# Feed-forward weight split: the low part of each unit's second slot is made by the scalar engine and an accumulating DMA instead of the vector engine

A Trainium2 kernel in raw Bass, reviewed for correctness before it was run.

## The reference

~~~python
import jax, jax.numpy as jnp
from jax import lax
import numpy as np
D_MODEL = 1024
BATCH = 1
SEQ = 512
DEPTH = 1
DEC_BATCH = 8
DEC_SEQ = 4
PAST_LEN = 4096
PAGE_SIZE = 128
D_CONV = D_MODEL
CONV_WIDTH = 31
CONV_BUF = CONV_WIDTH - 1
M_HEADS = 4
D_M = 2 * D_MODEL
DV = D_M // M_HEADS
DK = DV // 2
D_QK = M_HEADS * DK
D_FF = 4 * D_MODEL
CHUNK = 128
EPS = 1e-6
FGATE_BIAS_INIT = 3.0
IN_SIZES = (D_CONV, D_CONV, D_QK, D_QK, D_M, D_M, M_HEADS, M_HEADS, D_MODEL, D_MODEL)
D_IN = sum(IN_SIZES)
kernel_name = "conformer_mlstm_gated_hybrid_step"
def rmsnorm(x, g):
    xf = x.astype(jnp.float32)
    y = xf * lax.rsqrt(jnp.mean(xf * xf, axis=-1, keepdims=True) + EPS)
    return (y * g.astype(jnp.float32)).astype(x.dtype)
def layernorm(x, g, b):
    xf = x.astype(jnp.float32)
    mu = jnp.mean(xf, axis=-1, keepdims=True)
    xc = xf - mu
    y = xc * lax.rsqrt(jnp.mean(xc * xc, axis=-1, keepdims=True) + EPS)
    return (y * g.astype(jnp.float32) + b.astype(jnp.float32)).astype(x.dtype)
def split_in(proj):
    idx = []
    acc = 0
    for s in IN_SIZES[:-1]:
        acc += s
        idx.append(acc)
    return jnp.split(proj, idx, axis=-1)
def mlstm_scan(q, k, v, ig, lf, C0, n0, m0):
    B, T = q.shape[0], q.shape[1]
    L = min(CHUNK, T)
    NC = T // L
    mask = jnp.tril(jnp.ones((L, L), dtype=bool))
    def chunks(a):
        return jnp.moveaxis(a.reshape((B, NC, L) + a.shape[2:]), 1, 0)
    def step(carry, xs):
        C, n, m = carry
        qc, kc, vc, ic, fc = xs
        b = jnp.cumsum(fc, axis=1)
        D = b[:, :, None, :] - b[:, None, :, :] + ic[:, None, :, :]
        D = jnp.where(mask[None, :, :, None], D, -jnp.inf)
        inter = b + m[:, None, :]
        m_t = jnp.maximum(inter, jnp.max(D, axis=2))
        w_intra = jnp.exp(D - m_t[:, :, None, :])
        w_inter = jnp.exp(inter - m_t)
        s = jnp.einsum('bthk,bshk->btsh', qc, kc) * w_intra
        num = jnp.einsum('btsh,bshv->bthv', s, vc) + w_inter[..., None] * jnp.einsum('bhvk,bthk->bthv', C, qc)
        den = jnp.sum(s, axis=2) + w_inter * jnp.einsum('bhk,bthk->bth', n, qc)
        h = num / jnp.maximum(jnp.abs(den), jnp.exp(-m_t))[..., None]
        bL = b[:, -1]
        dL = bL[:, None, :] - b + ic
        m_new = jnp.maximum(bL + m, jnp.max(dL, axis=1))
        wk = jnp.exp(dL - m_new[:, None, :])
        dec = jnp.exp(bL + m - m_new)
        C_new = dec[..., None, None] * C + jnp.einsum('bsh,bshv,bshk->bhvk', wk, vc, kc)
        n_new = dec[..., None] * n + jnp.einsum('bsh,bshk->bhk', wk, kc)
        return (C_new, n_new, m_new), h
    (C, n, m), h = lax.scan(step, (C0, n0, m0),
                            (chunks(q), chunks(k), chunks(v), chunks(ig), chunks(lf)))
    h = jnp.moveaxis(h, 0, 1).reshape(B, T, M_HEADS, DV)
    return h, C, n, m
def trunk_layer(x, conv_buf, C0, n0, m0, g_pre_mix, w_in, b_in, w_dw, b_dw, g_cln, b_cln,
                w_conv_out, g_mh, w_m_out, w_o, g_post_mix, g_pre_ff, w_ff1, b_ff1, w_ff2, b_ff2,
                g_post_ff):
    B, T, _ = x.shape
    f32 = jnp.float32
    h = rmsnorm(x, g_pre_mix)
    proj = jnp.einsum('btd,de->bte', h, w_in) + b_in
    u_a, u_g, q, k, v, o, ig, fg, gate_conv, gate_m = split_in(proj)
    u = u_a * jax.nn.sigmoid(u_g)
    full = jnp.concatenate([conv_buf.astype(u.dtype), u], axis=1)
    c = lax.conv_general_dilated(full, w_dw[:, None, :], window_strides=(1,), padding='VALID',
                                 dimension_numbers=('NWC', 'WIO', 'NWC'),
                                 feature_group_count=D_CONV) + b_dw
    c = jax.nn.silu(layernorm(c, g_cln, b_cln))
    y_conv = jnp.einsum('btc,cd->btd', c, w_conv_out)
    new_buf = full[:, -CONV_BUF:]
    qh = q.reshape(B, T, M_HEADS, DK).astype(f32) * (DK ** -0.5)
    kh = k.reshape(B, T, M_HEADS, DK).astype(f32)
    vh = v.reshape(B, T, M_HEADS, DV).astype(f32)
    hm, C, n, m = mlstm_scan(qh, kh, vh, ig.astype(f32), jax.nn.log_sigmoid(fg.astype(f32)),
                             C0.astype(f32), n0.astype(f32), m0.astype(f32))
    hm = hm * lax.rsqrt(jnp.mean(hm * hm, axis=-1, keepdims=True) + EPS) \
        * g_mh.reshape(M_HEADS, DV).astype(f32)
    hm = hm.reshape(B, T, D_M).astype(x.dtype) * jax.nn.sigmoid(o)
    y_m = jnp.einsum('btm,md->btd', hm, w_m_out)
    mix = jax.nn.sigmoid(gate_conv) * y_conv + jax.nn.sigmoid(gate_m) * y_m
    x = x + rmsnorm(jnp.einsum('btd,de->bte', mix, w_o), g_post_mix)
    hf = rmsnorm(x, g_pre_ff)
    ff = jnp.einsum('btf,fd->btd', jnp.square(jax.nn.relu(jnp.einsum('btd,df->btf', hf, w_ff1) + b_ff1)), w_ff2) + b_ff2
    x = x + rmsnorm(ff, g_post_ff)
    return x, new_buf, C, n, m
def setup_inputs(seed: int = 0) -> dict:
    key = jax.random.key(seed)
    ks = jax.random.split(key, 32)
    nrm = jax.random.normal
    f32 = jnp.float32
    x_prompt = nrm(ks[0], (BATCH, SEQ, D_MODEL), f32)
    x_sample = nrm(ks[1], (DEC_BATCH, DEC_SEQ, D_MODEL), f32)
    state_conv = nrm(ks[2], (DEPTH, DEC_BATCH, CONV_BUF, D_CONV), f32)
    state_C = 0.1 * nrm(ks[3], (DEPTH, DEC_BATCH, M_HEADS, DV, DK), f32)
    state_n = 0.5 * nrm(ks[4], (DEPTH, DEC_BATCH, M_HEADS, DK), f32)
    state_m = nrm(ks[5], (DEPTH, DEC_BATCH, M_HEADS), f32)
    def gain(k, n):
        return 1.0 + 0.05 * nrm(k, (DEPTH, n), f32)
    f_start = sum(IN_SIZES[:7])
    b_in = 0.02 * nrm(ks[8], (DEPTH, D_IN), f32)
    b_in = b_in.at[:, f_start:f_start + M_HEADS].add(FGATE_BIAS_INIT)
    return {
        "x_prompt": x_prompt,
        "x_sample": x_sample,
        "state_conv": state_conv,
        "state_C": state_C,
        "state_n": state_n,
        "state_m": state_m,
        "g_pre_mix": gain(ks[6], D_MODEL),
        "w_in": nrm(ks[7], (DEPTH, D_MODEL, D_IN), f32) * D_MODEL ** -0.5,
        "b_in": b_in,
        "w_dw": nrm(ks[9], (DEPTH, CONV_WIDTH, D_CONV), f32) * CONV_WIDTH ** -0.5,
        "b_dw": 0.02 * nrm(ks[10], (DEPTH, D_CONV), f32),
        "g_cln": gain(ks[11], D_CONV),
        "b_cln": 0.02 * nrm(ks[12], (DEPTH, D_CONV), f32),
        "w_conv_out": nrm(ks[13], (DEPTH, D_CONV, D_MODEL), f32) * D_CONV ** -0.5,
        "g_mh": gain(ks[14], D_M),
        "w_m_out": nrm(ks[15], (DEPTH, D_M, D_MODEL), f32) * D_M ** -0.5,
        "w_o": nrm(ks[16], (DEPTH, D_MODEL, D_MODEL), f32) * D_MODEL ** -0.5,
        "g_post_mix": gain(ks[17], D_MODEL),
        "g_pre_ff": gain(ks[18], D_MODEL),
        "w_ff1": nrm(ks[19], (DEPTH, D_MODEL, D_FF), f32) * D_MODEL ** -0.5,
        "b_ff1": 0.02 * nrm(ks[20], (DEPTH, D_FF), f32),
        "w_ff2": nrm(ks[21], (DEPTH, D_FF, D_MODEL), f32) * D_FF ** -0.5,
        "b_ff2": 0.02 * nrm(ks[22], (DEPTH, D_MODEL), f32),
        "g_post_ff": gain(ks[23], D_MODEL),
    }
def reference(x_prompt, x_sample, state_conv, state_C, state_n, state_m,
              g_pre_mix, w_in, b_in, w_dw, b_dw, g_cln, b_cln, w_conv_out, g_mh, w_m_out,
              w_o, g_post_mix, g_pre_ff, w_ff1, b_ff1, w_ff2, b_ff2, g_post_ff):
    f32 = jnp.float32
    Bp = x_prompt.shape[0]
    yp, ys = x_prompt, x_sample
    cp_l, Cp_l, np_l, mp_l = [], [], [], []
    cs_l, Cs_l, ns_l, ms_l = [], [], [], []
    for d in range(DEPTH):
        prm = (g_pre_mix[d], w_in[d], b_in[d], w_dw[d], b_dw[d], g_cln[d], b_cln[d],
               w_conv_out[d], g_mh[d], w_m_out[d], w_o[d], g_post_mix[d], g_pre_ff[d],
               w_ff1[d], b_ff1[d], w_ff2[d], b_ff2[d], g_post_ff[d])
        buf0 = jnp.zeros((Bp, CONV_BUF, D_CONV), x_prompt.dtype)
        C0 = jnp.zeros((Bp, M_HEADS, DV, DK), f32)
        n0 = jnp.zeros((Bp, M_HEADS, DK), f32)
        m0 = jnp.zeros((Bp, M_HEADS), f32)
        yp, bp, Cp, npn, mp = trunk_layer(yp, buf0, C0, n0, m0, *prm)
        cp_l.append(bp); Cp_l.append(Cp); np_l.append(npn); mp_l.append(mp)
        ys, bs, Cs, nsn, ms = trunk_layer(ys, state_conv[d], state_C[d], state_n[d], state_m[d], *prm)
        cs_l.append(bs.astype(state_conv.dtype)); Cs_l.append(Cs.astype(state_C.dtype))
        ns_l.append(nsn.astype(state_n.dtype)); ms_l.append(ms.astype(state_m.dtype))
    return (yp, ys,
            jnp.stack(cp_l), jnp.stack(Cp_l), jnp.stack(np_l), jnp.stack(mp_l),
            jnp.stack(cs_l), jnp.stack(Cs_l), jnp.stack(ns_l), jnp.stack(ms_l))
_drawn_inputs = setup_inputs
def setup_inputs(seed=0):
    import zlib
    import numpy as np
    out = dict(_drawn_inputs(seed))
    spreads = {}
    factors = {'b_cln': 5.042, 'b_ff1': 4.228, 'b_ff2': 6.01}
    for name, (base, spread) in spreads.items():
        noise = np.random.default_rng([zlib.crc32(name.encode()), seed]).standard_normal(out[name].shape)
        drawn = base * np.exp(spread * noise) if base else spread * noise
        out[name] = __import__('jax').numpy.asarray(drawn.astype(out[name].dtype))
    for name, factor in factors.items():
        out[name] = (out[name] * factor).astype(out[name].dtype)
    return out
~~~

## The kernel before

This version passed the check below.

Parts that the change does not touch are left out, as marked.

~~~python
import math
import concourse.bass as bass
from concourse import mybir
from contextlib import ExitStack
P = 128
D_MODEL = 1024
KT = D_MODEL // P
SEQ = 512
DEC_B, DEC_T = 8, 4
NS = DEC_B * DEC_T
TT = SEQ + NS
FRONT = 272
BACK = TT - FRONT
PARTS = ((0, FRONT), (FRONT, TT))
WARM = 16
WIDTH = 31
HIST = WIDTH - 1
SROW = HIST + DEC_T
UCOLS = HIST + SEQ + DEC_B * SROW
HEADS = 4
DV, DK = 512, 256
VT, QT = DV // P, DK // P
ST = SEQ // P
EPS = 1e-6
RING = 4
C_RING = 4
PERHEAD = 2 * QT + 2 * VT
C_GLU = 0
C_HEAD = C_GLU + 2 * KT
C_GATE = C_HEAD + HEADS * PERHEAD
C_CONV = C_GATE + 2 * KT
C_MEM = C_CONV + KT
C_OUT = C_MEM + 2 * KT
C_FF = C_OUT + KT
HID = 16
PLAIN = 10
C_UNITS = C_FF + PLAIN
HALF = TT // 2
GROUPS, IN_GROUP, SLOTS = 4, 4, 6
ORDER_FF = ("d0 u5 d0 d0 u6 d0 u7 u8 d1 u9 d1 d1 u10 d1 u11 u12 d2 u13 d2 u14 u15 d2 d2 d3 d3 d3 d3").split()
UNITS = []
for _n, _name in enumerate(ORDER_FF):
    _k = int(_name[1:])
    UNITS.append(("up", _k // IN_GROUP, _k % IN_GROUP) if _name[0] == "u" else
                 ("down", _k, ORDER_FF[:_n].count(_name)))
N_UNITS = len(UNITS)
WHEN = {unit: t for t, unit in enumerate(UNITS)}
DOWNS = [t for t, unit in enumerate(UNITS) if unit[0] == "down"]
SUMS = 4
MAIN = ("P1", "P7", "P6", "P5", "P2", "P4", "P3")
LAST = ("P1", "P7", "P6", "P2", "P4", "P5", "P3")
PLACE = {"P1": (0,), "P7": (1,), "P6": (2,), "P5": (3,), "P2": (4,), "P4": (5,), "P3": (6,), "T0": (0, 1), "T1": (4, 5)}
BANK = {"P1": 0, "P2": 0, "P6": 1, "P7": 2, "P4": 2, "P5": 3, "P3": 3}
FORM = {"P1": 0, "P2": 1, "P3": 2, "P5": 3, "P6": 4, "P7": 5, "P4": 6}
SPLIT_OF = {"P1": "first", "P7": "first", "P6": "sums", "P5": "sums", "P2": "second", "P4": "second", "P3": "last",
            "T0": "first", "T1": "second"}
def is_down(t):
    return UNITS[t][0] == "down"
def steps_of(t):
    return ("T0", "T1") if not is_down(t) else LAST if t == N_UNITS - 1 else MAIN
def reader(t, name):
    return "act" if UNITS[t][0:2] == ("down", 0) and name not in ("P6", "P5") else "dve"
DONE, READ_AT, LAST_USE, SPLIT_AT = {}, {}, {}, {}
_reads, _used, _splits = {"act": 0, "dve": 0}, {}, 0
for _t in range(N_UNITS):
    for _name in steps_of(_t):
        DONE[_t, _name] = len(DONE) + 1
        _reads[reader(_t, _name)] += 1
        READ_AT[_t, _name] = _reads[reader(_t, _name)]
        for _p in PLACE[_name]:
            LAST_USE[_t, _p] = _used.get(_p)
            _used[_p] = (_t, _name)
    for _name in (("second", "first", "sums", "last") if _t == 0 else ("first", "sums", "second", "last") if is_down(_t)
                  else ("first", "second")):
        _splits += 1
        SPLIT_AT[_t, _name] = _splits
def up_chunk(j):
    return C_FF + 2 * HID * (j // HID) + j % HID
def down_chunk(g, j):
    return C_FF + 2 * HID * (g // 2) + HID + 2 * j + g % 2
def chunks_of(t):
    kind, g, n = UNITS[t]
    if kind == "up":
        return up_chunk(KT * g + n), up_chunk(KT * g + IN_GROUP + n)
    return down_chunk(g, 2 * n), down_chunk(g, 2 * n + 1)
def hidden_tile(p, m):
# ... lines 87 to 89 left out
OVER = GROUPS * IN_GROUP - 2
FREED = {p: WHEN["down", p // IN_GROUP - 1 - (p % IN_GROUP < 2), IN_GROUP - 1] for p in range(SLOTS, OVER)}
LAST_UP = WHEN["up", GROUPS - 1, IN_GROUP - 1]
FORMS_IN = {t: [] for t in range(N_UNITS)}
for _p in range(IN_GROUP, GROUPS * IN_GROUP):
    _t = WHEN["up", _p // IN_GROUP, _p % IN_GROUP] if _p > IN_GROUP else -1
    FORMS_IN[LAST_UP + _p - OVER + 1 if _p >= OVER else max(_t, FREED.get(_p, -1)) + 1].append(_p)
USES = ["q0", "q1", "k0", "k1", "v0", "v1", "v2", "v3",
        "o0", "cu0", "cu1", "o1", "cu2", "cu3", "o2", "o3",
        "pv0", "cu4", "cu5", "pv1", "cu6", "pv2", "pv3", "cu7"]
USES_HEAD = len(USES) // 2
BY_CHUNK = {"q0": 0, "q1": 1, "k0": 2, "k1": 3, "v3": 7, "o0": 8, "o1": 9, "o2": 10, "o3": 11}
BY_SLOT = [[n for n in USES[s::2] if n not in BY_CHUNK] for s in range(2)]
S_HEAD = KT
S_GATE = S_HEAD + HEADS * USES_HEAD
S_CONV = S_GATE + KT
S_MEM = S_CONV + KT // 2
S_OUT = S_MEM + KT // 2
S_FF = S_OUT + KT // 2
COLS = {}
# ... lines 110 to 115 left out
N_COLS = _at
R_NEGM, R_M, R_WINTER, R_WK, R_DEC = 0, TT, 2 * TT, 2 * TT + NS, 2 * TT + 2 * NS
N_ROW = R_DEC + DEC_B
PT_AT = [0, 512, 896, 1152]
N_PT = 1280
ORDER = [0, 2, 4, 6, 1, 3, 5, 7]
QUAD = 4
APART = NS + NS // QUAD
ST_AT = [(0, 0), (1, 0), (2, 0), (1, 384), (2, 256)]
V_TAPS = [(6, 9), (9, 11)]
O_TAPS = [(14, 16), (16, 16), (16, 22), (22, 24)]
PV_TAPS = [(24, 25), (25, 26), (26, 27), (27, 27)]
UPDATES = [(4, 5), (6,), (), (7,)]
SHARE = EPS * DV / P
CAP = SHARE * 1e36
DVE_PER_HEAD = 78
SQUARES_BEHIND = {2: (0, 1, 2), 3: (3, 4, 5), 4: (6, 7)}
# ... lines 133 to 143 left out
def hybrid_layer(nc, xT, wstream, w_gates, cols, b_gates, b_v, w_dw, hist, c_in, n_in, m_in,
                 yT, conv_p, conv_s, c_p, n_p, m_p, c_s, n_s, m_s):
    f32, f32r = mybir.dt.float32, mybir.dt.float32r
    ALU = mybir.AluOpType
    ACT = mybir.ActivationFunctionType
    X = mybir.AxisListType.X
    rows_dram = nc.dram_tensor("head_rows", (HEADS, N_ROW), f32, kind="Internal").ap()
    ctx = ExitStack()
    with ctx:
# ... lines 153 to 272 left out
        assert hm0 + 4 * form_ + 4 * HALF * 4 <= u0
        quarter_ = KT // 2 * P * 4
        s2 = at("s2", [P, KT // 2, P], f32, u0 + 2 * form_)
        kept = at("kept", [P, 3, TT], f32, u0 + KT * TT * 4)
        wraw2 = at("wraw2", [P, 2, KT, P], f32, tmp0 - 4 * quarter_)
        assert u0 + 2 * form_ + quarter_ <= u0 + KT * TT * 4 and u0 + 2 * form_ + quarter_ <= tmp0 - 4 * quarter_
        free_ = tmp0 + 6 * form_
        yacc = at("yacc", [P, KT, TT], f32, free_)
        s4 = at("s4", [P, KT // 2, P], f32, free_ + KT * TT * 4)
        common = at("common", [P, KT // 2, HALF], f32, free_ + KT * TT * 4 + quarter_)
        cq = at("cq", [P, 2, 2, TT], f32, late - 4 * TT * 4)
        assert free_ + KT * TT * 4 + quarter_ + KT // 2 * HALF * 4 <= late - 4 * TT * 4
        ring_at = 12416
        s1 = [at(f"s1_{n}", [P, KT // 2, P], f32, ring_at + (8 * n + 7) * quarter_) for n in range(2)]
        first_s1 = at("first_s1", [P, KT // 2, P], f32, free_ + (KT - 2) * TT * 4)
        psum = [ctx.enter_context(nc.psum_tensor(f"product{s}", [P, 2, 512], f32)) for s in range(2)]
        side = ctx.enter_context(nc.psum_tensor("side", [P, 4, 512], f32))
        def across(pair, lo=0, hi=TT):
            return pair.rearrange("p g n -> p (g n)")[:, 512 - FRONT + lo:512 - FRONT + hi]
        def piece(pair, g):
            return pair[:, 0, 512 - FRONT:512] if g == 0 else pair[:, 1, 0:BACK]
        def sem(name):
            return ctx.enter_context(nc.semaphore(name))
# ... lines 296 to 333 left out
            "wsum_ready", "ksum_ready", "d_ready", "cc_ready", "cst_ready"))
        conv_ready, mean_ready, xc_ready, cn_ready, csg_ready = (sem(n) for n in (
            "conv_ready", "mean_ready", "xc_ready", "cn_ready", "csg_ready"))
        mem_hi, mem_lo, mixed = sem("mem_hi"), sem("mem_lo"), sem("mixed")
        o_front, o_square, o_added, o_stat, ff_front, y_front = (sem(n) for n in (
            "o_front", "o_square", "o_added", "o_stat", "ff_front", "y_front"))
        y_normed, x1_ready, x1_moved = sem("y_normed"), sem("x1_ready"), sem("x1_moved")
        sum_made, split_hi, split_lo, product_done = sem("sum_made"), sem("split_hi"), sem("split_lo"), sem("product_done")
        bank_read = {eng: sem(f"bank_read_{eng}") for eng in _reads}
        cq_pos, cq_squared, tt_made, form_hi, form_lo = (sem(n) for n in (
            "cq_pos", "cq_squared", "tt_made", "form_hi", "form_lo"))
        rows_used, e_added = sem("rows_used"), sem("e_added")
        y_whole, y_squared, y_summed, y_gained = sem("y_whole"), sem("y_squared"), sem("y_summed"), sem("y_gained")
        tail_stat, tail_root = sem("tail_stat"), sem("tail_root")
        y_scaled = sem("y_scaled")
        block = ctx.enter_context(nc.Block())
        def c(name, j):
            return col[:, bass.ds(COLS[name] + j, 1)]
        def tile(buf, j, lo=0, n=TT):
# ... lines 353 to 371 left out
        def banks(t):
            return (psum[0], psum[1]) if t % 2 else (side[:, 0:2, :], side[:, 2:4, :])
        def sums_of(t, name):
            n = BANK[name]
            return banks(t)[n // 2][:, n % 2, 0:HALF]
        def s1_of(d):
            return s1[d % 2] if d > 0 else first_s1
        def raw_of(t):
            return wraw if t % 2 else wraw2
        def corners(buf):
            return buf.rearrange("p m (g t) -> p (m g) t", t=HALF)
        def was_read(eng, t, name):
            eng.wait_ge(bank_read[reader(t, name)], READ_AT[t, name])
        def product_of(eng, t, name):
            eng.wait_ge(product_done, DONE[t, name])
        def read(ins, t, name):
            return ins.then_inc(bank_read[reader(t, name)], 1)
        def slot_free(eng, t, place):
            if LAST_USE[t, place] is None:
                eng.wait_ge(chunk_done, C_UNITS - 2 + (place // 2 - (RING if place >= 4 else 0)) + 1)
            else:
                product_of(eng, *LAST_USE[t, place])
        def first_due(t):
            return 16 * (t // 2 + 2)
        def order_of(t):
            return DOWNS.index(t)
        def form_slot(p):
            return p - OVER + SLOTS if p >= OVER else p % SLOTS
# ... lines 400 to 411 left out
        def _(sp):
            stream = wstream.rearrange("(n s) p k m -> n s p k m", s=2)
            def first_chunk(s):
                sp.dma_start(wraw[:, s, :, :], wstream[s, :, :, :]).then_inc(raw_in[s], 16)
            first_chunk(0)
            for q in range(KT // 2):
# ... lines 418 to 424 left out
            sp.dma_start(nold[:, :, :, :], n_in).then_inc(const_in, 16)
            def load(first, last):
                with sp.Fori(first, last) as i:
                    for s in range(2):
# ... lines 429 to 435 left out
            def load_plain(k):
                sp.wait_ge(lo_done, C_FF + k - 1)
                sp.dma_start(wraw[:, k % 2, :, :], wstream[up_chunk(hidden_tile(k // 2, k % 2)), :, :, :]).then_inc(raw_in[k % 2], 16)
            for k in range(6):
                load_plain(k)
            sp.wait_ge(x1_ready, 2 * KT)
            sp.dma_start(yT, yc[:, :, :]).then_inc(x1_moved, 16)
            def unit_load(t):
                one, two = chunks_of(t)
                halves = wstream[one:two + 1:two - one, :, :, :].rearrange("a p (h k) m -> h p a (k m)", h=2)
                if t == 0:
                    sp.wait_ge(rows_used, 2)
                elif t == 1:
                    sp.wait_ge(lo_done, C_UNITS)
                else:
                    sp.wait_ge(split_lo, SPLIT_AT[t - 2, "first"])
                    if is_down(t - 2):
                        sp.wait_ge(sum_made, SUMS * order_of(t - 2) + SUMS - 1)
                if is_down(t):
                    sp.dma_start(raw_of(t)[:, 0, :, :].rearrange("p (a k) m -> p a (k m)", a=2), halves[0, :, :, :]).then_inc(first_in[t % 2], 16)
                else:
                    sp.dma_start(raw_of(t)[:, 0, :, :], wstream[one, :, :, :]).then_inc(first_in[t % 2], 16)
                if t >= 2:
                    sp.wait_ge(split_lo, SPLIT_AT[t - 2, "second"])
                    if is_down(t - 2):
                        sp.wait_ge(sum_made, SUMS * order_of(t - 2) + SUMS)
                if is_down(t):
                    sp.dma_start(raw_of(t)[:, 1, :, :].rearrange("p (a k) m -> p a (k m)", a=2), halves[1, :, :, :]).then_inc(second_in[t % 2], 16)
                else:
                    sp.dma_start(raw_of(t)[:, 1, :, :], wstream[two, :, :, :]).then_inc(second_in[t % 2], 16)
            load_plain(6)
            load_plain(7)
            unit_load(0)
            for k in range(8, PLAIN):
                load_plain(k)
            for t in range(1, N_UNITS):
                unit_load(t)
            sp.wait_ge(out_saved, 16 * 4)
# ... lines 474 to 479 left out
        def _(pool):
# ... lines 481 to 487 left out
            pool.memset(qm[:, :, :], 0.0).then_inc(pool_step, 1)
            pool.memset(row["one"][:, :], 1.0).then_inc(pool_step, 1)
            pool.wait_ge(pool_step, 9)
            pool.memset(row["one"][:, SEQ:TT].rearrange("h (b t) -> h b t", t=DEC_T)[:, :, 0:1], 0.0).then_inc(one_ready, 1)
            pool.affine_select(out=ident[:, :], in_=ident[:, :], compare_op=ALU.not_equal, fill=1.0, base=0,
                               pattern=[[-1, P]], channel_multiplier=1).then_inc(pool_step, 1)
# ... lines 494 to 578 left out
                prompt_state(h)
                pool.wait_ge(cst_saved, 16 * h + 16)
                bias_load(h + 1)
            states(HEADS - 1)
            prompt_state(HEADS - 1)
            pool.wait_ge(nn_ready, 2 * HEADS)
            pool.dma_start(n_s, nnew[:, :, :, :]).then_inc(small_saved, 16)
            pool.wait_ge(np_used, HEADS)
            pool.dma_start(n_p, npn[:, :, :]).then_inc(small_saved, 16)
            pool.wait_ge(x1_moved, 16)
            for g in range(2):
                part = slice(HALF * g, HALF * (g + 1))
                for half in range(2):
                    tiles = slice(KT // 2 * half, KT // 2 * (half + 1))
                    pool.wait_ge(y_scaled, 2 * g + half + 1)
                    pool.dma_start(yT[:, tiles, part], yacc[:, tiles, part], accum_op=ALU.add).then_inc(out_saved, 16)
        @block.scalar
        def _(act):
            def hi(i, per, k):
                act.wait_ge(raw_in[k % 2], 8 * per * i + 16 * (k // 2 + 1))
                if k >= RING:
                    act.wait_ge(chunk_done, per * i + (k - RING + 1))
                act.activation(whi[:, k % RING, :, :], wraw[:, k % 2, :, :], ACT.Copy).then_inc(hi_done, 1)
            def squares(n, src, k, depth=2):
                if not isinstance(n, int) or n >= depth:
# ... lines 604 to 606 left out
                act.activation(fr[:, k:k + 1, :], src, ACT.Square).then_inc(sq_ready, 1)
            def root(n, sums, count, table=True):
                if table:
                    act.preload_act_table_set("natural_log_exp_and_others")
                act.wait_ge(sums, count)
                act.activation(rst[:, :], across(side[:, 0:2, :]), ACT.Ln, bias=eps[:, :], scale=1.0 / D_MODEL).then_inc(ms_ready, 1)
                act.wait_ge(ms_ready, n)
                act.activation(rst[:, :], rst[:, :], ACT.Exp, scale=-0.5).then_inc(root_ready, 1)
            def operand(j, n, dst):
                act.wait_ge(tile_ready, n + 1)
# ... lines 617 to 621 left out
            for q in range(KT // 2):
                act.wait_ge(x_in[q], 16)
                for j in (2 * q, 2 * q + 1):
                    act.activation(tile(ghi, j), tile(x0, j), ACT.Copy, scale=c("g_pre_mix", j)).then_inc(ghi_ready, 1)
                if q == 1:
                    hi(0, 4, 1)
# ... lines 628 to 692 left out
            for j in range(QUAD):
                act.activation(mcol[NS * j:NS * (j + 1), :], side[0:NS, 3, 24:28], ACT.Exp, scale=-1.0).then_inc(rowT_used, 1)
            act.wait_ge(const_in, 32)
            act.wait_ge(pool_step, 24)
            with act.Fori(0, HEADS) as h:
# ... lines 698 to 728 left out
                act.wait_ge(kts_ready, h + 1)
                act.activation(kws[:, :], side[0:NS, 3, 0:DK], ACT.Copy, scale=wkcol[:, bass.ds(h, 1)]).then_inc(kws_ready, 1)
                act.wait_ge(kws_ready, h + 1)
                act.activation(kwh[:, :], kws[:, :], ACT.Copy).then_inc(kh_ready, 1)
                act.wait_ge(wkp_ready, h + 1)
                for half in range(2):
                    act.wait_ge(kt_ready, 2 * h + (half + 1))
                    for q in (2 * half, 2 * half + 1):
                        act.activation(kw[:, q, :], side[:, half, DK * (q % 2):DK * (q % 2 + 1)], ACT.Copy,
                                       scale=wkp[:, q:q + 1]).then_inc(kt_used, 1)
                act.wait_ge(kh_ready, h + 1)
                act.wait_ge(kl_ready, h + 1)
                apart(act)
                for q in range(3):
                    part = kwl[:, :] if q == 2 else kwh[:, :].bitcast(f32)
                    for n, b in enumerate(ORDER):
                        act.activation(kst[NS * q:NS * (q + 1), n, :], part, ACT.Copy, scale=own[:, b:b + 1]).then_inc(kst_ready, 1)
                split(8)
                split(9)
# ... lines 748 to 750 left out
                act.wait_ge(den_ready, h + 1)
                act.activation(sqacc[:, :], side[:, 0, :], ACT.Square, scale=SHARE ** 0.5).then_inc(den_squared, 1)
                act.activation(warm[:, :], eps[:, :], ACT.Sigmoid).then_inc(table_in, 1)
                split(10)
# ... lines 755 to 778 left out
                apart(act)
                act.activation(hs[:, :], side[:, 3, :], ACT.Copy, scale=sst[:, 1:2]).then_inc(hs_ready, 1)
                act.wait_ge(hs_ready, h + 1)
                act.activation(hsq[:, :], hs[:, :], ACT.Square, accum_out=sst[:, 2:3]).then_inc(hs_sq, 1)
                act.wait_ge(hs_sq, h + 1)
                act.activation(sst[:, 3:4], sst[:, 2:3], ACT.Ln, bias=eps[:, :], scale=1.0 / DV).then_inc(hs_var, 1)
                act.wait_ge(hs_var, h + 1)
                act.activation(sst[:, 4:5], sst[:, 3:4], ACT.Exp, scale=-0.5).then_inc(hs_std, 1)
                act.wait_ge(hs_std, h + 1)
                act.activation(hs[:, :], hs[:, :], ACT.Copy, scale=sst[:, 4:5]).then_inc(hs_norm, 1)
                weighted_square(1)
                state_out(0)
# ... lines 791 to 793 left out
                act.wait_ge(ss_ready, h + 1)
                act.activation(sqacc[:, :], side[:, 2, :], ACT.Ln, bias=tiny[:, :], scale=1.0 / DV).then_inc(var_ready, 1)
                act.wait_ge(var_ready, h + 1)
                act.activation(sqacc[:, :], sqacc[:, :], ACT.Exp, scale=-0.5).then_inc(std_ready, 1)
                act.wait_ge(conv_saved, 16 * 2)
                act.wait_ge(conv_sum, 2 * h + 2)
# ... lines 800 to 844 left out
            for j in range(KT - 2):
                hi(0, 4, C_OUT + j + 3)
                act.wait_ge(chunk_done, C_OUT + j + 1)
                squares(j + 2 * KT, slot(j % 2), j % 2)
                act.activation(tile(y, j), slot(j % 2), ACT.Copy, scale=c("g_post_mix", j)).then_inc(drained[j % 2], 1)
            hi(0, 4, C_OUT + KT + 1)
            def o_squared(s, g, done):
                act.wait_ge(sq_added, 3 * KT - 3 + s)
                act.activation(fr[:, s, slice(*PARTS[g])], piece(psum[s], g), ACT.Square).then_inc(done, 1)
            def o_copied(s, g, done):
                act.activation(y[:, KT - 2 + s, slice(*PARTS[g])], piece(psum[s], g), ACT.Copy,
                               scale=c("g_post_mix", KT - 2 + s)).then_inc(done, 1)
            def o_root(g, sums, count):
                part = slice(*PARTS[g])
                act.wait_ge(sums, count)
                act.activation(rst[:, part], piece(side, g), ACT.Ln, bias=eps[:, :], scale=1.0 / D_MODEL).then_inc(ms_ready, 1)
                act.wait_ge(ms_ready, 3 + g)
                act.activation(rst[:, part], rst[:, part], ACT.Exp, scale=-0.5).then_inc(root_ready, 1)
            def operand_hi(g, j):
                part = slice(*PARTS[g])
                act.wait_ge(x1_ready, KT * g + j + 1)
                act.activation(ahi[:, j, part], yc[:, j, part], ACT.Copy, scale=c("g_pre_ff", j)).then_inc(opnd_hi, 1)
            def keep(k, g):
                ins = act.activation(kept[:, k, slice(*PARTS[g])], piece(psum[k] if k < 2 else side[:, 2:4, :], g), ACT.Copy)
# ... lines 869 to 934 left out
            def first_split(t):
                slot_free(act, t, 0)
                slot_free(act, t, 1)
                act.wait_ge(first_in[t % 2], first_due(t))
                if is_down(t):
                    act.wait_ge(sum_made, SUMS * order_of(t) + 2)
                act.activation(whi[:, 0, :, :], raw_of(t)[:, 0, :, :], ACT.Copy).then_inc(split_hi, 1)
            def sums_split(t):
                slot_free(act, t, 2)
                slot_free(act, t, 3)
                act.wait_ge(sum_made, SUMS * order_of(t) + SUMS - 1)
                act.activation(whi[:, 1, 0:KT // 2, :], s2[:, :, :], ACT.Copy)
                act.activation(whi[:, 1, KT // 2:KT, :], s1_of(order_of(t))[:, :, :], ACT.Copy).then_inc(split_hi, 1)
            def second_split(t):
                slot_free(act, t, 4)
                slot_free(act, t, 5)
                act.wait_ge(second_in[t % 2], first_due(t))
                act.activation(whi[:, 2, :, :], raw_of(t)[:, 1, :, :], ACT.Copy).then_inc(split_hi, 1)
            def last_split(t):
                slot_free(act, t, 6)
                act.wait_ge(sum_made, SUMS * order_of(t) + SUMS)
                act.activation(whi[:, 3, 0:KT // 2, :], s4[:, :, :], ACT.Copy).then_inc(split_hi, 1)
            def y_square(n):
                act.wait_ge(y_whole, n + 1)
                if n == 2:
                    act.wait_ge(y_summed, 1)
                act.activation(cq[:, min(n, 1), :, :], yacc[:, 2 * n:2 * n + 2, :], ACT.Square).then_inc(y_squared, 1)
            def start_sum(t, name, n, corner):
                product_of(act, t, name)
                m = corner // 2
                read(act.activation(corners(yacc[:, 2 * n:2 * n + 2, :])[:, corner, :], sums_of(t, name), ACT.Identity,
                                    bias=c("b_ff2", 2 * n + m), scale=1.0 - 2.0 * m), t, name)
            positive(0, 0)
            positive(0, 1)
# ... lines 969 to 1036 left out
            def half_root(g):
                part = slice(HALF * g, HALF * (g + 1))
                act.wait_ge(tail_stat, g + 1)
                act.activation(rst[:, part], psum[0][:, g, 0:HALF], ACT.Ln, bias=eps[:, :], scale=1.0 / D_MODEL).then_inc(tail_root, 1)
                act.wait_ge(tail_root, 2 * g + 1)
                act.activation(rst[:, part], rst[:, part], ACT.Exp, scale=-0.5).then_inc(tail_root, 1)
            def half_gain(m, g):
                part = slice(HALF * g, HALF * (g + 1))
                act.activation(yacc[:, KT - 2 + m, part], yacc[:, KT - 2 + m, part], ACT.Copy,
                               scale=c("g_post_ff", KT - 2 + m)).then_inc(y_gained, 1)
            act.wait_ge(y_squared, IN_GROUP - 1)
            for j in range(KT - 2):
                act.activation(yacc[:, j, :], yacc[:, j, :], ACT.Copy, scale=c("g_post_ff", j)).then_inc(y_gained, 1)
            act.wait_ge(y_summed, 2)
            half_square(0, 0, 0)
# ... lines 1052 to 1063 left out
        def _(dve):
            V = nc.vector
# ... lines 1066 to 1188 left out
            def gate_rows():
# ... lines 1190 to 1195 left out
                V.tensor_tensor(rout[:, R_WK:R_DEC].rearrange("h (b t) -> h b t", t=DEC_T), seq("a"),
                                seq("M")[:, :, DEC_T - 1:DEC_T].broadcast_to([HEADS, DEC_B, DEC_T]), ALU.subtract).then_inc(rex_ready, 1)
                V.tensor_tensor(rout[:, R_DEC:N_ROW], m0[:, :], last, ALU.subtract).then_inc(rex_ready, 1)
            def gate_done():
                dve.wait_ge(rex_done, 1)
                dve.wait_ge(dve_step, st.n)
                V.tensor_copy(row["one"][:, 0:4], row["one"][:, 4:8]).then_inc(rows_ready, 1)
            for k, step in enumerate((gate_logits, gate_decay, gate_max, gate_rows)):
                lo(1, 4, k + 3)
# ... lines 1205 to 1221 left out
            with dve.Fori(0, HEADS) as h:
# ... lines 1223 to 1228 left out
                def split(k):
                    lo(h, PERHEAD, C_HEAD + k)
                def taps(first, last):
                    for tap in range(first, last):
                        for q in range(2):
# ... lines 1234 to 1559 left out
            def sums_made(t):
                d, raw = order_of(t), raw_of(t)
                a11, a21, a12, a22 = (raw[:, n // 2, KT // 2 * (n % 2):KT // 2 * (n % 2 + 1), :] for n in range(4))
                sum_1, n = s1_of(d)[:, :, :], SUMS * d
                dve.wait_ge(first_in[t % 2], first_due(t))
                dve.wait_ge(second_in[t % 2], first_due(t))
                if d == 1:
                    dve.wait_ge(chunk_done, C_FF + KT)
                if d > 1:
                    dve.wait_ge(split_lo, SPLIT_AT[DOWNS[d - 2], "sums"])
                V.tensor_tensor(sum_1, a21, a22, ALU.add).then_inc(sum_made, 1)
                dve.wait_ge(sum_made, n + 1)
                V.tensor_tensor(a21, a21, a11, ALU.add).then_inc(sum_made, 1)
                if d > 0:
                    dve.wait_ge(split_lo, SPLIT_AT[DOWNS[d - 1], "sums"])
                V.tensor_tensor(s2[:, :, :], sum_1, a11, ALU.add).then_inc(sum_made, 1)
                dve.wait_ge(second_in[t % 2], first_due(t))
                if d > 0:
                    dve.wait_ge(split_lo, SPLIT_AT[DOWNS[d - 1], "last"])
                dve.wait_ge(sum_made, n + SUMS - 1)
                V.tensor_tensor(s4[:, :, :], a12, s2[:, :, :], ALU.add).then_inc(sum_made, 1)
            def first_low(t):
                dve.wait_ge(split_hi, SPLIT_AT[t, "first"])
                V.tensor_tensor(wlo[:, 0, :, :], raw_of(t)[:, 0, :, :], whi[:, 0, :, :].bitcast(f32), ALU.subtract).then_inc(split_lo, 1)
            def sums_low(t):
                dve.wait_ge(split_hi, SPLIT_AT[t, "sums"])
                V.tensor_tensor(wlo[:, 1, 0:KT // 2, :], s2[:, :, :], whi[:, 1, 0:KT // 2, :].bitcast(f32), ALU.subtract)
                V.tensor_tensor(wlo[:, 1, KT // 2:KT, :], s1_of(order_of(t))[:, :, :], whi[:, 1, KT // 2:KT, :].bitcast(f32),
                                ALU.subtract).then_inc(split_lo, 1)
            def second_low(t):
                dve.wait_ge(split_hi, SPLIT_AT[t, "second"])
                V.tensor_tensor(wlo[:, 2, :, :], raw_of(t)[:, 1, :, :], whi[:, 2, :, :].bitcast(f32), ALU.subtract).then_inc(split_lo, 1)
            def last_low(t):
                dve.wait_ge(split_hi, SPLIT_AT[t, "last"])
                V.tensor_tensor(wlo[:, 3, 0:KT // 2, :], s4[:, :, :], whi[:, 3, 0:KT // 2, :].bitcast(f32), ALU.subtract).then_inc(split_lo, 1)
            def evict(t, m):
                p = hidden_pair(t)
                if m == 0:
                    cq_free(p - 2)
                product_of(dve, t, f"T{m}")
                read(V.tensor_tensor(cq[:, p % 2, m:m + 1, :], across(banks(t)[m]).rearrange("p (a t) -> p a t", a=1), rst3,
# ... lines 1601 to 1614 left out
            plain_scaled(2, 1)
            forms_made(1)
            lo(0, 4, C_FF + 8)
            cq_free(1)
            plain_scaled(3, 0)
            forms_made(2)
            lo(0, 4, C_FF + 9)
            plain_scaled(3, 1)
            sums_made(0)
            second_low(0)
            forms_made(3)
            first_low(0)
            cq_free(2)
            plain_scaled(4, 0)
            for t in range(N_UNITS):
                kind, g, n = UNITS[t]
                more, end = kind == "down" and g > 0, t == N_UNITS - 1
                if t == 0:
                    cq_free(3)
                    plain_scaled(IN_GROUP, 1)
                    sums_low(0)
                elif not is_down(t - 1):
                    evict(t - 1, 1)
                elif UNITS[t - 1][1] > 0:
                    n_ = UNITS[t - 1][2]
                    add_to(corners(yacc[:, 2 * n_:2 * n_ + 2, :])[:, 1, :], t - 1, "P3")
                    if UNITS[t - 1][1] == GROUPS - 1:
                        was_read(dve, t - 1, "P3")
                        add_common(n_).then_inc(y_whole, 1)
                if t > 0:
                    second_low(t)
                if kind == "down":
                    last_low(t)
                    y4, e = corners(yacc[:, 2 * n:2 * n + 2, :]), common[:, n, :]
                if more:
                    add_to(e, t, "P1")
                if not end and is_down(t + 1):
                    sums_made(t + 1)
                if more:
                    add_to(y4[:, 3, :], t, "P7", ALU.subtract)
# ... lines 1655 to 1699 left out
        def _(pe):
            def mm(out, lhsT, rhs, start, stop, check=False):
                return pe.matmul(out, lhsT, rhs, start=start, stop=stop, skip_group_check=check)
            def part(s, w, xhi, xlo, kt, first=True, last=True, x_at=0):
                for n, (a, b) in enumerate(((whi, xhi), (whi, xlo), (wlo, xhi))):
                    for g in range(2):
                        ins = mm(piece(psum[s] if s < 2 else side[:, 2:4, :], g), a[:, w, kt, :], b[:, x_at + kt, slice(*PARTS[g])],
                                 first and kt == 0 and n == 0, last and kt == KT - 1 and n == 2)
                return ins
            def product(s, w, xhi, xlo, first=True, last=True, x_at=0, arrive=None):
                for kt in range(KT):
                    if arrive is not None:
# ... lines 1712 to 2007 left out
            ins.then_inc(stat_ready, 1)
            for k in range(PLAIN - RING):
                alternate(1, k, C_FF, S_FF, ahi, alo)
            def bank_free(t, name):
                if t == 0:
                    pe.wait_ge(root_ready, 5)
                elif t == 1:
                    free(0 if BANK.get(name, 2 * (name == "T1")) < 2 else 1, S_FF + PLAIN // 2)
                elif is_down(t - 2):
                    for last in {"P1": ("P2",), "P6": ("P6",), "P7": ("P4",), "P5": ("P3",), "T0": ("P2", "P6"), "T1": ("P4", "P3")}[name]:
                        was_read(pe, t - 2, last)
                else:
                    was_read(pe, t - 2, "T0" if name in ("P1", "P6", "T0") else "T1")
            def whole(t, m):
                pe.wait_ge(split_lo, SPLIT_AT[t, SPLIT_OF[f"T{m}"]])
                bank_free(t, f"T{m}")
                for kt in range(KT):
                    for i, (a, b) in enumerate(((whi, ahi), (whi, alo), (wlo, ahi))):
                        for g in range(2):
                            ins = mm(piece(banks(t)[m], g), a[:, 2 * m, kt, :], b[:, kt, slice(*PARTS[g])],
                                     kt == 0 and i == 0, kt == KT - 1 and i == 2)
                ins.then_inc(product_done, 1)
            def seventh(t, name):
                _, g, n = UNITS[t]
                place, f = PLACE[name][0], FORM[name]
                opens = name in ("P1", "P7", "P6", "P5")
                pe.wait_ge(split_lo, SPLIT_AT[t, SPLIT_OF[name]])
                if opens:
                    bank_free(t, name)
                else:
                    was_read(pe, t, {"P2": "P1", "P4": "P7", "P3": "P5"}[name])
                for kt in range(KT // 2):
                    p = IN_GROUP * g + kt
                    i_ = form_slot(p)
                    if n == 0:
                        pe.wait_ge(form_lo, 3 * p + (1, 2, 2, 3, 3, 3, 3)[f])
                    for i, (a, b) in enumerate(((whi, hhi), (whi, hlo), (wlo, hhi))):
                        ins = mm(sums_of(t, name), a[:, place // 2, KT // 2 * (place % 2) + kt, :], b[i_][:, f, :],
                                 opens and kt == 0 and i == 0, name in ("P2", "P4", "P3", "P6") and kt == KT // 2 - 1 and i == 2, True)
                ins.then_inc(product_done, 1)
            for t in range(N_UNITS):
                for name in steps_of(t):
                    if is_down(t):
                        seventh(t, name)
                    else:
# ... lines 2053 to 2067 left out
def kernel(x_prompt, x_sample, state_conv, state_C, state_n, state_m, g_pre_mix, w_in, b_in, w_dw, b_dw, g_cln, b_cln,
# ... lines 2069 to 2115 left out
    for name, a in ins.items():
        arrays["in_" + name] = np.ascontiguousarray(a)
        aps[name] = nc.dram_tensor("in_" + name, a.shape, mybir.dt.float32, kind="ExternalInput").ap()
    for name, shape in outs.items():
        aps[name] = nc.dram_tensor("out_" + name, shape, mybir.dt.float32, kind="ExternalOutput").ap()
# ... lines 2121 to 2132 left out
~~~

## The change

The change takes one full-tile subtraction per feed-forward unit off the vector engine. For the second weight slot the scalar engine writes the negated rounded weights into `wlo[:, 2]`. A DMA from the Pool queue then adds the original weights from `wstream` through a float32 view, `wlo_sum`, leaving raw minus high in place. Counters for `split_lo` are renumbered as `LOW_AT`, and two new semaphores, `whole_hi` and `second_lo`, report the high copy and the finished low part.

~~~diff
--- before.py
+++ after.py
@@ -59,10 +59,10 @@
 def steps_of(t):
     return ("T0", "T1") if not is_down(t) else LAST if t == N_UNITS - 1 else MAIN
 def reader(t, name):
     return "act" if UNITS[t][0:2] == ("down", 0) and name not in ("P6", "P5") else "dve"
-DONE, READ_AT, LAST_USE, SPLIT_AT = {}, {}, {}, {}
-_reads, _used, _splits = {"act": 0, "dve": 0}, {}, 0
+DONE, READ_AT, LAST_USE, SPLIT_AT, LOW_AT = {}, {}, {}, {}, {}
+_reads, _used, _splits, _lows = {"act": 0, "dve": 0}, {}, 0, 0
 for _t in range(N_UNITS):
     for _name in steps_of(_t):
         DONE[_t, _name] = len(DONE) + 1
         _reads[reader(_t, _name)] += 1
@@ -73,8 +73,10 @@
     for _name in (("second", "first", "sums", "last") if _t == 0 else ("first", "sums", "second", "last") if is_down(_t)
                   else ("first", "second")):
         _splits += 1
         SPLIT_AT[_t, _name] = _splits
+        _lows += _name != "second"
+        LOW_AT[_t, _name] = _lows
 def up_chunk(j):
     return C_FF + 2 * HID * (j // HID) + j % HID
 def down_chunk(g, j):
     return C_FF + 2 * HID * (g // 2) + HID + 2 * j + g % 2
@@ -282,8 +284,9 @@
         common = at("common", [P, KT // 2, HALF], f32, free_ + KT * TT * 4 + quarter_)
         cq = at("cq", [P, 2, 2, TT], f32, late - 4 * TT * 4)
         assert free_ + KT * TT * 4 + quarter_ + KT // 2 * HALF * 4 <= late - 4 * TT * 4
         ring_at = 12416
+        wlo_sum = at("wlo_sum", [P, RING, KT, P], f32, ring_at + 8 * quarter_)
         s1 = [at(f"s1_{n}", [P, KT // 2, P], f32, ring_at + (8 * n + 7) * quarter_) for n in range(2)]
         first_s1 = at("first_s1", [P, KT // 2, P], f32, free_ + (KT - 2) * TT * 4)
         psum = [ctx.enter_context(nc.psum_tensor(f"product{s}", [P, 2, 512], f32)) for s in range(2)]
         side = ctx.enter_context(nc.psum_tensor("side", [P, 4, 512], f32))
@@ -339,8 +342,9 @@
             "o_front", "o_square", "o_added", "o_stat", "ff_front", "y_front"))
         y_normed, x1_ready, x1_moved = sem("y_normed"), sem("x1_ready"), sem("x1_moved")
         sum_made, split_hi, split_lo, product_done = sem("sum_made"), sem("split_hi"), sem("split_lo"), sem("product_done")
         bank_read = {eng: sem(f"bank_read_{eng}") for eng in _reads}
+        whole_hi, second_lo = sem("whole_hi"), sem("second_lo")
         cq_pos, cq_squared, tt_made, form_hi, form_lo = (sem(n) for n in (
             "cq_pos", "cq_squared", "tt_made", "form_hi", "form_lo"))
         rows_used, e_added = sem("rows_used"), sem("e_added")
         y_whole, y_squared, y_summed, y_gained = sem("y_whole"), sem("y_squared"), sem("y_summed"), sem("y_gained")
@@ -377,8 +381,11 @@
         def s1_of(d):
             return s1[d % 2] if d > 0 else first_s1
         def raw_of(t):
             return wraw if t % 2 else wraw2
+        def halves_of(t):
+            one, two = chunks_of(t)
+            return wstream[one:two + 1:two - one, :, :, :].rearrange("a p (h k) m -> h p a (k m)", h=2)
         def corners(buf):
             return buf.rearrange("p m (g t) -> p (m g) t", t=HALF)
         def was_read(eng, t, name):
             eng.wait_ge(bank_read[reader(t, name)], READ_AT[t, name])
@@ -447,17 +454,17 @@
                     sp.wait_ge(rows_used, 2)
                 elif t == 1:
                     sp.wait_ge(lo_done, C_UNITS)
                 else:
-                    sp.wait_ge(split_lo, SPLIT_AT[t - 2, "first"])
+                    sp.wait_ge(split_lo, LOW_AT[t - 2, "first"])
                     if is_down(t - 2):
                         sp.wait_ge(sum_made, SUMS * order_of(t - 2) + SUMS - 1)
                 if is_down(t):
                     sp.dma_start(raw_of(t)[:, 0, :, :].rearrange("p (a k) m -> p a (k m)", a=2), halves[0, :, :, :]).then_inc(first_in[t % 2], 16)
                 else:
                     sp.dma_start(raw_of(t)[:, 0, :, :], wstream[one, :, :, :]).then_inc(first_in[t % 2], 16)
                 if t >= 2:
-                    sp.wait_ge(split_lo, SPLIT_AT[t - 2, "second"])
+                    sp.wait_ge(whole_hi, t - 1)
                     if is_down(t - 2):
                         sp.wait_ge(sum_made, SUMS * order_of(t - 2) + SUMS)
                 if is_down(t):
                     sp.dma_start(raw_of(t)[:, 1, :, :].rearrange("p (a k) m -> p a (k m)", a=2), halves[1, :, :, :]).then_inc(second_in[t % 2], 16)
@@ -584,8 +591,17 @@
             pool.wait_ge(nn_ready, 2 * HEADS)
             pool.dma_start(n_s, nnew[:, :, :, :]).then_inc(small_saved, 16)
             pool.wait_ge(np_used, HEADS)
             pool.dma_start(n_p, npn[:, :, :]).then_inc(small_saved, 16)
+            def low_second(t):
+                pool.wait_ge(split_hi, SPLIT_AT[t, "second"])
+                low = wlo_sum[:, 2, :, :]
+                if is_down(t):
+                    pool.dma_start(low.rearrange("p (a k) m -> p a (k m)", a=2), halves_of(t)[1, :, :, :], accum_op=ALU.add).then_inc(second_lo, 16)
+                else:
+                    pool.dma_start(low, wstream[chunks_of(t)[1], :, :, :], accum_op=ALU.add).then_inc(second_lo, 16)
+            for t in range(N_UNITS):
+                low_second(t)
             pool.wait_ge(x1_moved, 16)
             for g in range(2):
                 part = slice(HALF * g, HALF * (g + 1))
                 for half in range(2):
@@ -948,9 +964,10 @@
             def second_split(t):
                 slot_free(act, t, 4)
                 slot_free(act, t, 5)
                 act.wait_ge(second_in[t % 2], first_due(t))
-                act.activation(whi[:, 2, :, :], raw_of(t)[:, 1, :, :], ACT.Copy).then_inc(split_hi, 1)
+                act.activation(wlo[:, 2, :, :], raw_of(t)[:, 1, :, :], ACT.Copy, scale=-1.0).then_inc(split_hi, 1)
+                act.activation(whi[:, 2, :, :], raw_of(t)[:, 1, :, :], ACT.Copy).then_inc(whole_hi, 1)
             def last_split(t):
                 slot_free(act, t, 6)
                 act.wait_ge(sum_made, SUMS * order_of(t) + SUMS)
                 act.activation(whi[:, 3, 0:KT // 2, :], s4[:, :, :], ACT.Copy).then_inc(split_hi, 1)
@@ -1565,18 +1582,18 @@
                 dve.wait_ge(second_in[t % 2], first_due(t))
                 if d == 1:
                     dve.wait_ge(chunk_done, C_FF + KT)
                 if d > 1:
-                    dve.wait_ge(split_lo, SPLIT_AT[DOWNS[d - 2], "sums"])
+                    dve.wait_ge(split_lo, LOW_AT[DOWNS[d - 2], "sums"])
                 V.tensor_tensor(sum_1, a21, a22, ALU.add).then_inc(sum_made, 1)
                 dve.wait_ge(sum_made, n + 1)
                 V.tensor_tensor(a21, a21, a11, ALU.add).then_inc(sum_made, 1)
                 if d > 0:
-                    dve.wait_ge(split_lo, SPLIT_AT[DOWNS[d - 1], "sums"])
+                    dve.wait_ge(split_lo, LOW_AT[DOWNS[d - 1], "sums"])
                 V.tensor_tensor(s2[:, :, :], sum_1, a11, ALU.add).then_inc(sum_made, 1)
                 dve.wait_ge(second_in[t % 2], first_due(t))
                 if d > 0:
-                    dve.wait_ge(split_lo, SPLIT_AT[DOWNS[d - 1], "last"])
+                    dve.wait_ge(split_lo, LOW_AT[DOWNS[d - 1], "last"])
                 dve.wait_ge(sum_made, n + SUMS - 1)
                 V.tensor_tensor(s4[:, :, :], a12, s2[:, :, :], ALU.add).then_inc(sum_made, 1)
             def first_low(t):
                 dve.wait_ge(split_hi, SPLIT_AT[t, "first"])
@@ -1585,11 +1602,8 @@
                 dve.wait_ge(split_hi, SPLIT_AT[t, "sums"])
                 V.tensor_tensor(wlo[:, 1, 0:KT // 2, :], s2[:, :, :], whi[:, 1, 0:KT // 2, :].bitcast(f32), ALU.subtract)
                 V.tensor_tensor(wlo[:, 1, KT // 2:KT, :], s1_of(order_of(t))[:, :, :], whi[:, 1, KT // 2:KT, :].bitcast(f32),
                                 ALU.subtract).then_inc(split_lo, 1)
-            def second_low(t):
-                dve.wait_ge(split_hi, SPLIT_AT[t, "second"])
-                V.tensor_tensor(wlo[:, 2, :, :], raw_of(t)[:, 1, :, :], whi[:, 2, :, :].bitcast(f32), ALU.subtract).then_inc(split_lo, 1)
             def last_low(t):
                 dve.wait_ge(split_hi, SPLIT_AT[t, "last"])
                 V.tensor_tensor(wlo[:, 3, 0:KT // 2, :], s4[:, :, :], whi[:, 3, 0:KT // 2, :].bitcast(f32), ALU.subtract).then_inc(split_lo, 1)
             def evict(t, m):
@@ -1620,9 +1634,8 @@
             forms_made(2)
             lo(0, 4, C_FF + 9)
             plain_scaled(3, 1)
             sums_made(0)
-            second_low(0)
             forms_made(3)
             first_low(0)
             cq_free(2)
             plain_scaled(4, 0)
@@ -1640,10 +1653,8 @@
                     add_to(corners(yacc[:, 2 * n_:2 * n_ + 2, :])[:, 1, :], t - 1, "P3")
                     if UNITS[t - 1][1] == GROUPS - 1:
                         was_read(dve, t - 1, "P3")
                         add_common(n_).then_inc(y_whole, 1)
-                if t > 0:
-                    second_low(t)
                 if kind == "down":
                     last_low(t)
                     y4, e = corners(yacc[:, 2 * n:2 * n + 2, :]), common[:, n, :]
                 if more:
@@ -2017,10 +2028,16 @@
                     for last in {"P1": ("P2",), "P6": ("P6",), "P7": ("P4",), "P5": ("P3",), "T0": ("P2", "P6"), "T1": ("P4", "P3")}[name]:
                         was_read(pe, t - 2, last)
                 else:
                     was_read(pe, t - 2, "T0" if name in ("P1", "P6", "T0") else "T1")
+            def low_made(t, name):
+                if SPLIT_OF[name] == "second":
+                    pe.wait_ge(whole_hi, t + 1)
+                    pe.wait_ge(second_lo, 16 * (t + 1))
+                else:
+                    pe.wait_ge(split_lo, LOW_AT[t, SPLIT_OF[name]])
             def whole(t, m):
-                pe.wait_ge(split_lo, SPLIT_AT[t, SPLIT_OF[f"T{m}"]])
+                low_made(t, f"T{m}")
                 bank_free(t, f"T{m}")
                 for kt in range(KT):
                     for i, (a, b) in enumerate(((whi, ahi), (whi, alo), (wlo, ahi))):
                         for g in range(2):
@@ -2030,9 +2047,9 @@
             def seventh(t, name):
                 _, g, n = UNITS[t]
                 place, f = PLACE[name][0], FORM[name]
                 opens = name in ("P1", "P7", "P6", "P5")
-                pe.wait_ge(split_lo, SPLIT_AT[t, SPLIT_OF[name]])
+                low_made(t, name)
                 if opens:
                     bank_free(t, name)
                 else:
                     was_read(pe, t, {"P2": "P1", "P4": "P7", "P3": "P5"}[name])
~~~

## The check

The check is the build for the chip, then a run in the instruction-level simulator with its race detector on. The run must end, and the outputs must be finite and agree with the reference within bounds. The ways it can end:

A. it passes
B. a data race: two accesses to the same memory (SBUF, PSUM or DRAM) that nothing orders, a PSUM bank conflict among them
C. a semaphore race: a wait that different increments can meet, or an increment or clear that is not ordered with a wait and can change what the wait sees
D. deadlock or hang: instructions wait on each other for ever, whether the build finds the cycle, the simulator stops, or the run times out
E. NaN or inf turns up in an output or on the way
F. wrong values: finite, but they differ from the reference by more than the check allows
G. a read of memory that was never written or still holds another tile's data, or an access out of bounds
H. the build refuses the kernel: no space, an operand or instruction that the hardware rules do not allow, or a check of the builder such as low-precision accumulation
I. the chip stops the program with an error

## The review, before the run

**Address of the view.** `wlo_sum` sits at `ring_at + 8 * quarter_`. `quarter_` is 4·128·4 = 2048 bytes and one ring is 4·8·128·4 = 16384 bytes, which is 8 quarters. `s1[0]` at quarter 7 and `s1[1]` at quarter 15 are the unused last quarters of `whi` and `wlo`, so `wlo` starts at quarter 8. The view matches.

**`wlo[:, 2]`, one unit.** ACT writes it and increments `split_hi`. Pool waits `split_hi >= SPLIT_AT[t, "second"]`, accumulates, and increments `second_lo` by 16. PE waits `second_lo >= 16 * (t + 1)` in `low_made`. This is a complete chain.

**`wlo[:, 2]`, next unit.** ACT waits `slot_free` for places 4 and 5. Every unit uses both places: P2 and P4 in a down unit, T1 in an up unit. `product_done` comes from the last matmul, whose stationary operand is `wlo`, so it covers the low reads too.

For t = 0 the wait for place 4 is `chunk_done >= 122 - 2 - 2 + 1 = 119`. That is chunk 118, the last plain chunk in slot 2 (118 mod 4 = 2).

**`second_lo` with several DMAs.** DMA t+1 is issued only after `second_split(t + 1)`. That follows the products of unit t, and those waited for DMA t. At most one is in flight, so a partial count from a later DMA cannot satisfy an earlier wait.

**`whi[:, 2]`.** `split_hi` now fires before the high copy, so it no longer covers that copy. PE waits `whole_hi >= t + 1`, and P2, P4 and T1 are the only readers.

**`raw_of(t)[:, 1]`.** ACT reads it twice. The load of unit t waits `whole_hi >= t - 1`, which is the second read of unit t-2. DVE reads it only in `sums_made`, still covered by `sum_made`. `a21` lies in `raw[:, 0]`, so nothing alters the second half, and it still equals what the DMA adds.

**`split_lo` counts.** DVE now increments for first, sums and last only. `LOW_AT` counts exactly those, in unit order. For t = 0 it gives 1, 2, 3; an up unit adds one. The visible DVE order remains first and sums of t+1 after last of t. Visible waits in SP, DVE and PE are all converted. An old `SPLIT_AT` wait on `split_lo` in an omitted line could hang, but none is visible.

**Deadlock.** Pool needs only ACT's progress, and ACT gains no wait. The other Pool work in this phase is the final output accumulation, which needs finished units anyway. The earlier Pool waits (`nn_ready`, `np_used`) belong to the head phase.

**Lost implicit order.** DVE no longer waits for ACT's second split. `first_low(t + 1)` and `last_low(t)` wait for later `split_hi` values, and `evict` and `add_to` wait for products. The old wait implied P2 and P4 of the previous unit but never P3, so reuse of form slots could not have rested on it alone.

**Shapes.** An up unit adds a `[P, KT, P]` chunk. A down unit uses `p a (k m)` on both sides with `halves_of(t)[1]`, the same layout as the load.

**Numerics and dtype.** Negation commutes with symmetric rounding, and raw minus high is exact in fp32. If float32r keeps about 12 significant bits, the remainder fits, so leaving it unrounded loses nothing that matters. The DMA is float32 to float32, so it does not cast. The Trainium skill's DMA: Bandwidth & Descriptors page ties accumulation to the GpSimd queue, which is the queue used here, and speaks of accumulation into SBUF as well as HBM.

**Least trusted place.** The float32 DMA into memory that PE reads as float32r. A builder check that traces rounding by address would refuse it. One that goes by tensor sees ACT and DVE write `wlo` as float32r. Two more semaphores are a smaller build risk, since the full list is not visible.

A 0.85, B 0.03, C 0.02, D 0.03, E 0.005, F 0.02, G 0.01, H 0.03, I 0.005

Forecast: A

## The result

The version read memory that it had not written, or went out of bounds.

~~~text
RuntimeError: Attempt to read data for sbuf tensor wlo_sum_160 (id: 117) accessed memory that's potentially conflicting with
  - wlo_51 (line 162, 
~~~

## The repair

A later version passed the same check. Against the failing version:

~~~diff
--- before.py
+++ after.py
@@ -279,19 +279,18 @@
         wraw2 = at("wraw2", [P, 2, KT, P], f32, tmp0 - 4 * quarter_)
         assert u0 + 2 * form_ + quarter_ <= u0 + KT * TT * 4 and u0 + 2 * form_ + quarter_ <= tmp0 - 4 * quarter_
         free_ = tmp0 + 6 * form_
         yacc = at("yacc", [P, KT, TT], f32, free_)
         s4 = at("s4", [P, KT // 2, P], f32, free_ + KT * TT * 4)
         common = at("common", [P, KT // 2, HALF], f32, free_ + KT * TT * 4 + quarter_)
         cq = at("cq", [P, 2, 2, TT], f32, late - 4 * TT * 4)
         assert free_ + KT * TT * 4 + quarter_ + KT // 2 * HALF * 4 <= late - 4 * TT * 4
         ring_at = 12416
-        wlo_sum = at("wlo_sum", [P, RING, KT, P], f32, ring_at + 8 * quarter_)
         s1 = [at(f"s1_{n}", [P, KT // 2, P], f32, ring_at + (8 * n + 7) * quarter_) for n in range(2)]
         first_s1 = at("first_s1", [P, KT // 2, P], f32, free_ + (KT - 2) * TT * 4)
         psum = [ctx.enter_context(nc.psum_tensor(f"product{s}", [P, 2, 512], f32)) for s in range(2)]
         side = ctx.enter_context(nc.psum_tensor("side", [P, 4, 512], f32))
         def across(pair, lo=0, hi=TT):
             return pair.rearrange("p g n -> p (g n)")[:, 512 - FRONT + lo:512 - FRONT + hi]
         def piece(pair, g):
             return pair[:, 0, 512 - FRONT:512] if g == 0 else pair[:, 1, 0:BACK]
         def sem(name):
@@ -588,19 +587,19 @@
                 bias_load(h + 1)
             states(HEADS - 1)
             prompt_state(HEADS - 1)
             pool.wait_ge(nn_ready, 2 * HEADS)
             pool.dma_start(n_s, nnew[:, :, :, :]).then_inc(small_saved, 16)
             pool.wait_ge(np_used, HEADS)
             pool.dma_start(n_p, npn[:, :, :]).then_inc(small_saved, 16)
             def low_second(t):
                 pool.wait_ge(split_hi, SPLIT_AT[t, "second"])
-                low = wlo_sum[:, 2, :, :]
+                low = wlo[:, 2, :, :]
                 if is_down(t):
                     pool.dma_start(low.rearrange("p (a k) m -> p a (k m)", a=2), halves_of(t)[1, :, :, :], accum_op=ALU.add).then_inc(second_lo, 16)
                 else:
                     pool.dma_start(low, wstream[chunks_of(t)[1], :, :, :], accum_op=ALU.add).then_inc(second_lo, 16)
             for t in range(N_UNITS):
                 low_second(t)
             pool.wait_ge(x1_moved, 16)
             for g in range(2):
                 part = slice(HALF * g, HALF * (g + 1))
~~~

## Which parts matter

Each of these was run through the same check:

- only the part of the repair at lines 597 to 597 (from `low = wlo_sum[:, 2, :, :]`) of the failing version: passed the check

## Why

**The fault.** The change gives one region of SBUF two tensor names. `wlo` was already there, and the change adds `wlo_sum = at("wlo_sum", [P, RING, KT, P], f32, ring_at + 8 * quarter_)`. The tool message confirms that the two overlap.

The negated high part is written under one name: `act.activation(wlo[:, 2, :, :], raw_of(t)[:, 1, :, :], ACT.Copy, scale=-1.0).then_inc(split_hi, 1)`. The low part is finished under the other. `low_second` sets `low = wlo_sum[:, 2, :, :]` and issues a `pool.dma_start` into it with `accum_op=ALU.add`.

An accumulating DMA is not a pure write. As the Trainium skill's "DMA: Bandwidth & Descriptors" page says, it reads its destination and later writes it. The destination is therefore also a source, read under the name `wlo_sum`.

**Order of events.**
1. The simulator refuses a read such as this DMA's, of SBUF bytes that still belong to another tensor.
2. The visible code writes nothing through `wlo_sum` except these accumulates, so the first one must read before that name has been written.
3. In code order the first one is trip t = 0 of `for t in range(N_UNITS): low_second(t)`. Unit 0 is `d0`, so it takes the down branch. Its wait is `split_hi >= SPLIT_AT[0, "second"]`, which is 1 because unit 0 lists "second" first.
4. That wait is met by the scalar engine's write through `wlo`, so the bytes belong to `wlo` when the DMA reads them.
5. The tool answers "Attempt to read data for sbuf tensor wlo_sum_160 (id: 117) accessed memory that's potentially conflicting with" and lists `wlo_51`.

The semaphore order is sound, since the wait puts the write before the read. Ownership of the bytes is what fails.

**The repair.** The line that matters is `low = wlo[:, 2, :, :]`. The accumulate now reads and writes the tensor that the scalar engine wrote and that PE reads through `wlo`. A run with only this line changed passed.

Deleting the declaration of `wlo_sum` is clean-up. The run of line 597 alone kept it and passed, so an overlapping tensor that nothing accesses does no harm here.

The repair is a real cure for what the simulator objects to, because `wlo_sum` is not accessed any more. It changes no order, wait or count.

**Not settled.** The message is cut off, and it names neither the trip nor the instruction. Had the read been let through, PE's later read through `wlo` of bytes written through `wlo_sum` might have been refused in turn; not run. The base and dtype of `wlo` stand in omitted lines. So the evidence shows an overlap, not an exact match of addresses, and does not show whether the repaired DMA casts to float32r. If it does, the same skill page allows a cast from the GpSimd queue.

## On a chip

Probably no harm on a chip: if `wlo_sum` starts where `wlo` starts, both names give the DMA the same addresses, and the wait on `split_hi` puts the write before the accumulate. This rests on the shown code and the address arithmetic. The base and dtype of `wlo` are in omitted lines; if it is float32r, what PE makes of bytes that the DMA wrote as float32 is not settled here. Nothing was run on a chip.

## The review in hindsight

The review worked out the addresses and stopped at "The view matches." It then called the path from the scalar engine through Pool to PE "a complete chain". Both steps treat the overlap as a question of addresses and semaphores. Neither asks whether the simulator lets a read under one name see bytes written under another.

Its least trusted place was the right line, "The float32 DMA into memory that PE reads as float32r", but only the dtype and a builder check were weighed there. G got 0.01. That sentence also takes `wlo` to be float32r, which no visible line declares.

The code offered two signs. First, an `accum_op` DMA reads its destination, and no visible line writes `wlo_sum` any other way, so its first read comes before any write under that name. Second, the version that passed shows no clear case of this in the lines printed. Where it needs another dtype it reads `whi[:, 0, :, :].bitcast(f32)`, a view of the same tensor. Where `s1` lies over a spare quarter of a ring, `sums_made` writes it as `sum_1` before `sums_split` and `sums_low` read it through `s1_of`.

The count checks on `LOW_AT`, `whole_hi` and `second_lo` held: the run with only line 597 changed left them as they were and passed.

## What to carry to other kernels

When a change lays a second tensor over an existing one, list every read through each name and check that the last write to those bytes went through the same name. Semaphore order and equal addresses are still needed, but do not by themselves satisfy a simulator that tracks which tensor owns the bytes. Count an accumulating DMA as a read of its destination when making that list. Where the original tensor can serve as the operand, use it rather than a second allocation at the same address.
